# A change to a kernel

A Trainium2 kernel in Tile for eight cores. Each change is traced through the code before it is run; then its result is given, and at the end why.

## The inputs

From the reference program:

~~~python
D_MODEL = 1024
BATCH = 1
SEQ = 1024
DEPTH = 1
D_MIX = D_MODEL
HEAD_DIM = 64
D_ATTN = D_MIX // 2
D_CONV = D_MIX - D_ATTN
N_HEADS = D_ATTN // HEAD_DIM
N_KV_HEADS = 2
GQA_GROUP = N_HEADS // N_KV_HEADS
D_KV = N_KV_HEADS * HEAD_DIM
WINDOW = 128
BLOCK = WINDOW
CONV_WIDTH = 31
N_BUCKETS = 32
MAX_DISTANCE = 128
D_FF = 2816
FFN_CONV_WIDTH = 3
LN_EPS = 1e-5
DEEPNORM_ALPHA = (2.0 * DEPTH) ** 0.25
DEEPNORM_BETA = (8.0 * DEPTH) ** -0.25
Q_END = D_ATTN
K_END = Q_END + D_KV
V_END = K_END + D_KV
A_END = V_END + D_CONV
D_IN = A_END + D_CONV
kernel_name = "hybrid_swa_sink_conformer_convffn_deepnorm"
_first_inputs = setup_float32
_narrow_inputs = setup_float32
~~~

The reference program's inputs, by name, type and shape, before any split over the cores:

~~~text
x: bfloat16 [1, 1024, 1024]
w_in: bfloat16 [1, 1024, 1792]
b_in: bfloat16 [1, 1792]
attn_sinks: bfloat16 [1, 8]
rel_bias_table: bfloat16 [32, 8]
conv_dw_w: bfloat16 [1, 31, 512]
conv_dw_b: bfloat16 [1, 512]
conv_ln_g: bfloat16 [1, 512]
conv_ln_b: bfloat16 [1, 512]
attn_out_gain: bfloat16 [1, 512]
conv_out_gain: bfloat16 [1, 512]
w_out: bfloat16 [1, 1024, 1024]
b_out: bfloat16 [1, 1024]
ln1_g: bfloat16 [1, 1024]
ln1_b: bfloat16 [1, 1024]
w_up: bfloat16 [1, 1024, 5632]
ffn_dw_w: bfloat16 [1, 3, 5632]
ffn_dw_b: bfloat16 [1, 5632]
w_down: bfloat16 [1, 2816, 1024]
ln2_g: bfloat16 [1, 1024]
ln2_b: bfloat16 [1, 1024]
~~~

## The kernel

This version passes the check below.

~~~python
import math
import ml_dtypes
import numpy as np
import concourse.bass as bass
import concourse.tile as tile
from concourse import mybir
from concourse.kernels.custom_comms.operand import DstId, remote_transfer
from concourse.libnrt import (
    TRN2_NUM_CORES_PER_NODE,
    PhysicalAddress,
    get_dma_mask_from_physical,
    logical_to_physical_core_id,
)
BF = mybir.dt.bfloat16
F32 = mybir.dt.float32
ACT = mybir.ActivationFunctionType
ALU = mybir.AluOpType
AX = mybir.AxisListType.X
ALPHA = 2.0 ** 0.25
EPS = 1e-5
NEG = -1e30
NODE = TRN2_NUM_CORES_PER_NODE
def input_shard_spec():
    return {}
def _bucket(n):
    nf = np.maximum(n, 16).astype(np.float32)
    large = 16 + (np.log(nf / np.float32(16)) / np.float32(math.log(8.0)) * np.float32(16)).astype(np.int32)
    return np.where(n < 16, n, np.minimum(large, 31))
def _constants():
    bf = ml_dtypes.bfloat16
    eye = np.eye(128, dtype=np.float32)
    mats = np.concatenate([eye, eye[:, ::-1], np.tile(eye[0:32, 0:32], (4, 1))], axis=1).astype(bf)
    onehot = np.zeros((32, 128), np.float32)
    for e in range(128, 256):
        onehot[_bucket(np.array(255 - e)), e - 128] = 1.0
    flags = np.zeros((8, 8), np.float32)
    for r in range(8):
        flags[r, 0] = NEG if r == 0 else 0.0
        flags[r, 1] = 0.0 if r == 0 else 1.0
        flags[r, 2] = 1.0 - r % 2
        flags[r, 3] = r % 2
    return mats, onehot.astype(bf), flags
def _peer(arm, rank):
    node_logical = arm.logical - arm.logical % 8 + rank
    phys = logical_to_physical_core_id(node_logical % NODE, arm.node_id_4, trn_type="TRN2")
    me = arm.pa.phys % NODE
    return PhysicalAddress.from_phys(arm.pa.phys - me + phys), get_dma_mask_from_physical(me, phys)
def _take(mask, n, skip=0):
    bits = [e for e in range(16) if mask >> e & 1]
    skip = skip if skip >= 0 else len(bits) + skip
    assert len(bits) >= skip + n
    return sum(1 << e for e in bits[skip:skip + n])
def _bc(ap, dims):
    return bass.AP(tensor=ap.tensor, offset=ap.offset, ap=[list(ap.ap[0])] + [list(d) for d in dims])
def kernel(tc, ins, outs):
    from contextlib import ExitStack
    nc = tc.nc
    out = outs[0]
    out2 = out[0] if len(out.shape) == 3 else out
    x = ins["x"][0]
    w_in = ins["w_in"][0]
    w_out = ins["w_out"][0]
    w_up = ins["w_up"][0]
    w_down = ins["w_down"][0]
    b_in = ins["b_in"]
    vec = nc.vector
    act = nc.scalar
    pool = nc.gpsimd
    pe = nc.tensor
    sp = nc.sync
    ET = mybir.EngineType
    mats_np, onehot_np, flags_np = _constants()
    mats_d = nc.inline_tensor(mats_np, name="k_mats")
    onehot_d = nc.inline_tensor(onehot_np, name="k_onehot")
    flags_d = nc.inline_tensor(flags_np, name="k_flags")
    scratch = nc.dram_tensor("bias_scratch", [8, 384], BF)
    es = ExitStack()
    with es, nc.allow_non_contiguous_dma(reason="small parameter rows"):
        sb = es.enter_context(tc.sbuf_pool(name="sb", bufs=1))
        es.enter_context(tc.manual_schedule(engines={ET.PE, ET.DVE, ET.Activation, ET.Pool, ET.SP}))
        def T(shape, dt, name, **kw):
            return sb.tile(shape, dt, name=name, tag=name, **kw)
        eb_cm = tc.sbuf_pool(name="eb", bufs=1)
        eb = eb_cm.__enter__()
        w1_cm = tc.sbuf_pool(name="w1", bufs=1, side="right")
        w1 = w1_cm.__enter__()
        ps = es.enter_context(tc.psum_pool(name="ps", bufs=1))
        def E(shape, dt, name, **kw):
            return eb.tile(shape, dt, name=name, tag=name, **kw)
        def PS(shape, dt, name, b):
            return ps.tile(shape, dt, name=name, tag=f"b{b}", bufs=1)
        L = T([128, 8, 128], BF, "L")
        LH = T([128, 16], BF, "LH")
        R = T([128, 1024], BF, "R")
        wi = w_in.rearrange("(k p) n -> p k n", p=128)
        diag = E([128, 4, 32, 32], BF, "diag")
        xin = E([128, 2, 1024], BF, "xin")
        mats = T([128, 288], BF, "mats")
        ident = mats[:, 0:128]
        antid = mats[:, 128:256]
        id32 = mats[:, 256:288]
        wa = w1.tile([128, 8, 512], BF, name="wa", tag="wa")
        wg = w1.tile([128, 8, 512], BF, name="wg", tag="wg")
        wqkv = w1.tile([128, 8, 768], BF, name="wqkv", tag="wqkv")
        prow1 = E([128, 128], BF, "prow1")
        prowb = E([14, 128], BF, "prowb")
        prow2 = E([32, 128], BF, "prow2")
        prow3 = E([128, 128], BF, "prow3")
        onehot = E([32, 128], BF, "onehot")
        table = E([32, 8], BF, "table")
        flags = T([128, 8], F32, "flags")
        sink_b = T([128, 8], BF, "sink_b")
        bv = E([128, 128], BF, "bv")
        act.dma_start(out=wa[:, 0:4, 0:256], in_=wi[:, 0:4, 768:1024])
        pid_sp = sp.partition_id()
        c_sp = pid_sp % 2
        sp.dma_start(out=xin[:, 1, :], in_=x[bass.ds(pid_sp * 128, 128), :])
        p_sp = (pid_sp + 7) % 8
        sp.dma_start(out=xin[96:128, 0, :], in_=x[bass.ds(p_sp * 128 + 96, 32), :])
        sp.dma_start(out=wa[:, 4:8, 0:256], in_=wi[:, 4:8, 768:1024])
        sp.dma_start(out=wg[:, :, 0:256], in_=wi[:, :, 1280:1536])
        act.dma_start(out=mats[:], in_=mats_d[:, :])
        act.dma_start(out=table[:], in_=ins["rel_bias_table"][:, :])
        act.dma_start(out=onehot[:], in_=onehot_d[:, :])
        pool.dma_start(out=prow1[0:124, :], in_=ins["conv_dw_w"][0].rearrange("t (j c) -> (t j) c", c=128))
        rows1 = E([1, 512], BF, "rows1")
        act.dma_start(out=rows1[:, 0:512], in_=ins["conv_dw_b"][0:1, :])
        pool.dma_start(out=prowb[:], in_=b_in[0].rearrange("(r c) -> r c", c=128))
        pid_pl = pool.partition_id()
        pool.dma_start(out=flags[:], in_=flags_d[bass.ds(pid_pl, 1), :].to_broadcast([128, 8]))
        pool.dma_start(out=prow2[0:4, :], in_=ins["conv_ln_g"][0].rearrange("(r c) -> r c", c=128))
        pool.dma_start(out=prow2[4:8, :], in_=ins["conv_ln_b"][0].rearrange("(r c) -> r c", c=128))
        pool.dma_start(out=prow2[8:12, :].rearrange("j (v d) -> j v d", v=2),
                       in_=ins["attn_out_gain"][0].rearrange("(v j d) -> j v d", v=2, j=4))
        pool.dma_start(out=prow2[12:16, :], in_=ins["conv_out_gain"][0].rearrange("(r c) -> r c", c=128))
        pool.dma_start(out=prow2[16:24, :], in_=ins["ln1_g"][0].rearrange("(r c) -> r c", c=128))
        pool.dma_start(out=prow2[24:32, :], in_=ins["ln1_b"][0].rearrange("(r c) -> r c", c=128))
        pool.dma_start(out=sink_b[:], in_=ins["attn_sinks"][0:1, :].to_broadcast([128, 8]))
        pool.dma_start(out=bv[:], in_=b_in[0:1, 640:768].to_broadcast([128, 128]))
        zz = T([128, 128], BF, "zz")
        vec.memset(zz[:], 0.0)
        ones = T([128, 128], BF, "ones")
        vec.memset(ones[:], 1.0)
        o512 = T([128, 1], BF, "o512")
        vec.memset(o512[:], 1.0 / 512)
        mhalf = T([128, 1], F32, "mhalf")
        vec.memset(mhalf[:], -0.5)
        vrow = E([8, 384], BF, "vrow")
        vec.memset(vrow[:], NEG)
        def warm(n, b):
            d_ = PS([128, 128], F32, "warm", b)
            for _ in range(n):
                pe.matmul(d_[:], lhsT=zz[:], rhs=zz[:], start=True, stop=True)
        warm(34, 0)
        tabp = E([32, 8], BF, "tabp")
        vec.tensor_copy(tabp[:].rearrange("q (v p h) -> q v p h", v=2, p=2), table[:].rearrange("q (v h p) -> q v p h", v=2, p=2))
        vps = PS([8, 128], F32, "vps", 1)
        pe.matmul(vps[:], lhsT=tabp[:], rhs=onehot[:], start=True, stop=True)
        vec.tensor_copy(vrow[:, 128:256], vps[:])
        sp.dma_start(out=scratch[:, :], in_=vrow[:])
        sp.dma_start(out=wa[:, :, 256:512], in_=wi[:, :, 1024:1280])
        sp.dma_start(out=wg[:, :, 256:512], in_=wi[:, :, 1536:1792])
        brev = E([128, 8, 256], BF, "brev")
        sk = scratch[:, :]
        def load_qkv(c0, c1):
            sp.dma_start(out=wqkv[:, :, c0:c1], in_=wi[:, :, c0:c1])
        def load_bias(v_):
            sp.dma_start(out=brev[:, 4 * v_:4 * v_ + 4, :],
                         in_=bass.AP(tensor=sk.tensor, offset=sk.offset + 4 * v_ * 384, ap=[[1, 128], [384, 4], [1, 256]]))
        sp.dma_start(out=xin[0:96, 0, :], in_=x[bass.ds(p_sp * 128, 96), :])
        load_qkv(512, 768)
        load_qkv(0, 256)
        load_bias(0)
        load_qkv(256, 512)
        load_bias(1)
        wo = E([128, 8, 1024], BF, "wo")
        woa = w_out[0:512, :].rearrange("(v j p) n -> v p j n", v=2, p=64)
        bo = E([128, 1024], BF, "bo")
        sp.dma_start(out=bo[:], in_=ins["b_out"][0:1, :].to_broadcast([128, 1024]))
        sp.dma_start(out=wo[:, 4:8, :], in_=w_out[512:1024, :].rearrange("(k p) n -> p k n", p=128))
        sp.dma_start(out=wo[0:64, 0:4, :], in_=woa[0])
        sp.dma_start(out=wo[64:128, 0:4, :], in_=woa[1])
        wup = T([128, 2, 8, 1408], BF, "wup")
        wuv = w_up.rearrange("(k p) n -> p k n", p=128)
        def load_up(c0, c1, v_):
            return sp.dma_start(out=wup[:, v_, :, c0:c1], in_=wuv[:, :, bass.ds(c_sp * 1408 + 2816 * v_ + c0, c1 - c0)])
        load_up(0, 512, 0)
        load_up(0, 512, 1)
        load_up(512, 1024, 0)
        pt1 = PS([128, 124], BF, "pt1", 2)
        pe.transpose(pt1[:], prow1[0:124, :], ident[0:124, 0:124])
        ptb = PS([128, 14], BF, "ptb", 3)
        pe.transpose(ptb[:], prowb[:], ident[0:14, 0:14])
        dw = E([128, 4, 32, 2], BF, "dw")
        vec.memset(dw[:, :, 31, :], 0.0)
        h = E([128, 4, 160], BF, "h")
        vec.memset(h[:, :, 158:160], 0.0)
        for d in range(2):
            vec.tensor_scalar(out=dw[:, :, 0:31, d], in0=pt1[:].rearrange("p (t j) -> p j t", j=4), scalar1=0.5, scalar2=None, op0=ALU.mult)
        def build_diag(half):
            vec.tensor_tensor(out=_bc(diag[:, 2 * half:2 * half + 2], [[32, 64], [2, 16], [1, 2]]), in0=_bc(id32, [[0, 64], [2, 16], [1, 2]]),
                              in1=_bc(dw[:, 2 * half:2 * half + 2], [[2, 64], [0, 16], [1, 2]]), op=ALU.mult)
        for s in range(4):
            src = ins["ffn_dw_w"][0, s] if s < 3 else ins["ffn_dw_b"][0]
            for v_ in range(2):
                pool.dma_start(out=prow3[22 * s + 11 * v_:22 * s + 11 * v_ + 11, :],
                               in_=src.rearrange("(r c) -> r c", c=128)[bass.ds(pid_pl % 2 * 11 + 22 * v_, 11), :])
        xT = E([128, 8, 256], BF, "xT")
        for hf in range(2):
            tp = PS([128, 4, 128], BF, "tp", 4 + hf)
            for k in range(4):
                pe.transpose(tp[:, k, :], xin[:, 1, 512 * hf + 128 * k:512 * hf + 128 * k + 128], ident)
            (vec.tensor_copy if hf else act.copy)(xT[:, 4 * hf:4 * hf + 4, 128:256], tp[:])
        tp = PS([128, 8, 32], BF, "tp", 6)
        for k in range(8):
            pe.transpose(tp[:, k, :], xin[96:128, 0, 128 * k:128 * k + 128], ident[96:128, 96:128])
        vec.tensor_copy(xT[:, :, 96:128], tp[:])
        def x_rest():
            for hf in range(2):
                tp = PS([128, 4, 96], BF, "tp", 4 + hf)
                for k in range(4):
                    pe.transpose(tp[:, k, :], xin[0:96, 0, 512 * hf + 128 * k:512 * hf + 128 * k + 128], ident[0:96, 0:96])
                (vec.tensor_copy if hf else act.copy)(xT[:, 4 * hf:4 * hf + 4, 0:96], tp[:])
        build_diag(0)
        pc = T([128, 46], F32, "pc")
        vec.tensor_copy(pc[:, 0:14], ptb[:])
        hpc = T([128, 24], F32, "hpc")
        vec.tensor_scalar(out=hpc[:, 0:14], in0=pc[:, 0:14], scalar1=0.5, scalar2=None, op0=ALU.mult)
        bq8 = T([128, 4], F32, "bq8")
        vec.tensor_scalar(out=bq8[:], in0=pc[:, 0:4], scalar1=0.125, scalar2=None, op0=ALU.mult)
        build_diag(1)
        def ag(j, wt, nm_, b):
            p_ = PS([128, 158], F32, nm_, b)
            for k in range(8):
                pe.matmul(p_[:], lhsT=wt[:, k, 128 * j:128 * j + 128], rhs=xT[:, k, 98:256], start=k == 0, stop=k == 7)
            return p_
        def av_of(j, ap_):
            av = eb.tile([128, 158], F32, name="av", tag="av", bufs=4)
            vec.tensor_scalar(out=av[:], in0=ap_[:], scalar1=pc[:, 6 + j:7 + j], scalar2=None, op0=ALU.add)
            return av
        def th_of(j, gp_):
            th = eb.tile([128, 158], F32, name="th", tag="th", bufs=2)
            act.activation(th[:], gp_[:], ACT.Tanh, bias=hpc[:, 10 + j:11 + j], scale=0.5)
            return th
        def hmul(j, av, th):
            vec.scalar_tensor_tensor(out=h[:, j, 0:158], in0=th[:], scalar=1.0, in1=av[:], op0=ALU.add, op1=ALU.mult)
            vec.tensor_scalar(out=h[:, j, 0:30], in0=h[:, j, 0:30], scalar1=flags[:, 1:2], scalar2=None, op0=ALU.mult)
        cvb = E([128, 4, 4, 131], BF, "cvb")
        def conv(u):
            cvp = [PS([128, 2, 131], F32, "cvp", ((6, 7, 0, 1), (7, 2, 3, 4))[u][i]) for i in range(4)]
            for jj in range(2):
                j = 2 * u + jj
                for m in range(8):
                    for i in range(4):
                        p = slice(32 * i, 32 * i + 32)
                        pe.matmul(cvp[i][:, jj, :], lhsT=diag[p, j, 4 * m:4 * m + 4, :], rhs=h[p, j, 4 * m:4 * m + 131],
                                  start=m == 0, stop=m == 7, skip_group_check=True)
            for i in range(4):
                (act.copy if i % 2 else vec.tensor_copy)(cvb[:, i, 2 * u:2 * u + 2, :], cvp[i][:])
        def conv_sum(u):
            for c in range(4):
                for i in range(4):
                    for j in (2 * u, 2 * u + 1):
                        pe.matmul(cv[:, 128 * j + 32 * i:128 * j + 32 * i + 32], lhsT=cvb[:, i, j, c:c + 128], rhs=ident[:, 32 * c:32 * c + 32],
                                  start=False, stop=c == 3, skip_group_check=True)
        def rstd_of(name, var_ap, parts=128, eps=EPS):
            r_ = T([parts, 1], F32, name)
            v_ = T([parts, 1], F32, name + "_v")
            vec.tensor_scalar(out=v_[:], in0=var_ap, scalar1=eps, scalar2=None, op0=ALU.add)
            pool.tensor_tensor(out=r_[:], in0=v_[:], in1=mhalf[0:parts, :], op=ALU.pow)
            return r_
        a0 = av_of(0, ag(0, wa, "ap_", 0))
        a1 = av_of(1, ag(1, wa, "ap_", 1))
        hmul(0, a0, th_of(0, ag(0, wg, "gp_", 2)))
        hmul(1, a1, th_of(1, ag(1, wg, "gp_", 3)))
        a2 = av_of(2, ag(2, wa, "ap_", 4))
        a3 = av_of(3, ag(3, wa, "ap_", 5))
        conv(0)
        g_ = ag(2, wg, "gp_", 2)
        x_rest()
        hmul(2, a2, th_of(2, g_))
        hmul(3, a3, th_of(3, ag(3, wg, "gp_", 3)))
        pt2 = PS([128, 32], BF, "pt2", 0)
        pe.transpose(pt2[:], prow2[:], ident[0:32, 0:32])
        vec.tensor_copy(pc[:, 14:46], pt2[:])
        vec.tensor_scalar(out=hpc[:, 14:22], in0=pc[:, 14:22], scalar1=0.5, scalar2=None, op0=ALU.mult)
        gA = T([128, 4], F32, "gA")
        vec.tensor_copy(gA[:].rearrange("q (p h) -> q p h", p=2), pc[:, 22:26].rearrange("q (h p) -> q p h", p=2))
        PERM = (0, 2, 1, 3)
        kp = PS([128, 256], F32, "kp", 1)
        for k in range(8):
            pe.matmul(kp[:], lhsT=wqkv[:, k, 512:640], rhs=xT[:, k, :], start=k == 0, stop=k == 7)
        kT = T([128, 256], BF, "kT")
        vec.tensor_scalar(out=kT[:], in0=kp[:], scalar1=pc[:, 4:5], scalar2=None, op0=ALU.add)
        vec.memset(kT[:, 0:1], 0.0)
        kS = T([128, 256], BF, "kS")
        vec.tensor_copy(kS[0:64, :], kT[64:128, :])
        vec.tensor_copy(kS[64:128, :], kT[0:64, :])
        qT = T([128, 4, 128], BF, "qT")
        S = []
        def q_of(kv):
            qp = PS([128, 2, 128], F32, "qp", 6)
            for j in range(2):
                for k in range(8):
                    pe.matmul(qp[:, j, :], lhsT=wqkv[:, k, 256 * kv + 128 * j:256 * kv + 128 * j + 128], rhs=xT[:, k, 128:256], start=k == 0, stop=k == 7)
            return qp
        def q_evac(kv, qp):
            for j in range(2):
                c = slice(2 * kv + j, 2 * kv + j + 1)
                if kv:
                    vec.tensor_scalar(out=qT[:, 2 * kv + j, :], in0=qp[:, j, :], scalar1=0.125, scalar2=bq8[:, c], op0=ALU.mult, op1=ALU.add)
                else:
                    act.activation(qT[:, 2 * kv + j, :], qp[:, j, :], ACT.Identity, bias=bq8[:, c], scale=0.125)
        def s_bias(kv):
            for u in range(2):
                s_ = PS([128, 2, 256], F32, "S", 2 * kv + u)
                S.append(s_)
                pe.matmul(s_[:], lhsT=antid, rhs=brev[:, 4 * kv + 2 * u:4 * kv + 2 * u + 2, :], start=True, stop=False, skip_group_check=True)
        def mask_bias(kv):
            hs = slice(4 * kv, 4 * kv + 4)
            vec.tensor_scalar(out=brev[:, hs, 1:128], in0=brev[:, hs, 1:128], scalar1=flags[:, 0:1], scalar2=None, op0=ALU.add)
            vec.tensor_copy(brev[:, hs, 0].rearrange("q (p h) -> q p h", p=2), sink_b[:, hs].rearrange("q (h p) -> q p h", p=2))
        def s_of(kv):
            for j in (0, 2, 1, 3):
                hd = 4 * kv + PERM[j]
                p0 = 64 * (hd % 2)
                pe.matmul(S[2 * kv + j // 2][:, j % 2, :], lhsT=qT[p0:p0 + 64, hd // 2, :], rhs=(kT if kv == hd % 2 else kS)[p0:p0 + 64, :],
                          start=False, stop=True, skip_group_check=True)
        nm = T([128, 8], F32, "nm")
        den = T([128, 8], F32, "den")
        rden = T([128, 8], F32, "rden")
        P = E([128, 8, 256], BF, "P")
        PT = E([128, 2, 2, 512], BF, "PT")
        def smax(g_):
            gs = slice(2 * g_, 2 * g_ + 2)
            vec.tensor_reduce(out=nm[:, gs], in_=S[g_][:], axis=AX, op=ALU.max, negate=True)
            for j in range(2):
                hd = 2 * g_ + j
                act.activation(P[:, hd, :], S[g_][:, j, :], ACT.Exp, bias=nm[:, hd:hd + 1], accum_out=den[:, hd:hd + 1])
        def recip(kv):
            hs = slice(4 * kv, 4 * kv + 4)
            vec.reciprocal(rden[:, hs], den[:, hs])
        def normalise(hd, on_act):
            if on_act == 2:
                pool.tensor_scalar(out=P[:, hd, :], in0=P[:, hd, :], scalar1=rden[:, hd:hd + 1], scalar2=None, op0=ALU.mult)
            elif on_act:
                act.activation(P[:, hd, :], P[:, hd, :], ACT.Copy, scale=rden[:, hd:hd + 1])
            else:
                vec.tensor_scalar(out=P[:, hd, :], in0=P[:, hd, :], scalar1=rden[:, hd:hd + 1], scalar2=None, op0=ALU.mult)
        def pt_t(kv):
            r = []
            for kt in range(2):
                pt = PS([128, 4, 128], BF, "pt", 2 * kv + kt)
                r.append(pt)
                for j in range(4):
                    pe.transpose(pt[:, j, :], P[:, 4 * kv + j, 128 * kt:128 * kt + 128], ident)
            return r
        def pt_e(kv, pt):
            act.copy(PT[:, kv, 0, :], pt[0][:].rearrange("p j q -> p (j q)"))
            vec.tensor_copy(PT[:, kv, 1, :], pt[1][:].rearrange("p j q -> p (j q)"))
        cn = E([128, 512], BF, "cn")
        cts = []
        def ct_of(hf):
            cs = slice(256 * hf, 256 * hf + 256)
            vec.tensor_scalar(out=cn[:, cs], in0=cv[:, cs], scalar1=mv[:, 0:1], scalar2=rs[:], op0=ALU.subtract, op1=ALU.mult)
            ct = PS([128, 2, 128], BF, "ct", (4, 7)[hf])
            cts.append(ct)
            for j in range(2):
                pe.transpose(ct[:, j, :], cn[:, 256 * hf + 128 * j:256 * hf + 128 * j + 128], ident)
        def ot_of(kv):
            for kt in range(2):
                pe.matmul(OT[64 * kv:64 * kv + 64, :], lhsT=v[:, kt, 64 * kv:64 * kv + 64], rhs=PT[:, kv, kt, :], start=kt == 0, stop=kt == 1)
        v = T([128, 2, 128], BF, "v")
        def v_of(blk):
            for k in range(8):
                pe.matmul(vp[:, blk, :], lhsT=xT[:, k, 128 * blk:128 * blk + 128], rhs=wqkv[:, k, 640:768], start=k == 0, stop=k == 7)
        xb = E([128, 1024], F32, "xb")
        pool.tensor_scalar(out=xb[:], in0=xin[:, 1, :], scalar1=ALPHA, scalar2=None, op0=ALU.mult)
        conv(1)
        q_evac(0, q_of(0))
        mask_bias(0)
        cv = PS([128, 512], F32, "cv", 5)
        pe.matmul(cv[:], lhsT=ones[0:1, :], rhs=rows1[:, 0:512], start=True, stop=False, skip_group_check=True)
        conv_sum(0)
        s_bias(0)
        s_of(0)
        pool.tensor_tensor(out=xb[:], in0=xb[:], in1=bo[:], op=ALU.add)
        mask_bias(1)
        smax(0)
        qp1 = q_of(1)
        smax(1)
        q_evac(1, qp1)
        conv_sum(1)
        st = T([128, 6], F32, "st")
        vec.bn_stats(st[:], cv[:])
        mv = T([128, 2], F32, "mv")
        vec.bn_aggr(mv[:], st[:])
        rs = rstd_of("rs_c", mv[:, 1:2])
        s_bias(1)
        s_of(1)
        vp = PS([128, 2, 128], F32, "vp", 6)
        v_of(0)
        recip(0)
        normalise(0, True)
        normalise(1, True)
        normalise(2, 2)
        normalise(3, 2)
        smax(2)
        ct_of(0)
        v_of(1)
        zt = E([128, 4, 128], F32, "zt")
        tz = E([128, 4, 128], F32, "tz")
        ztg = E([128, 4, 128], F32, "ztg")
        ygc = E([128, 4, 128], BF, "ygc")
        yTf = E([128, 2, 128], F32, "yTf")
        yTc = E([128, 4, 128], BF, "yTc")
        sqc = E([128, 4, 128], BF, "sqc")
        def zt_of(hf):
            hh = slice(2 * hf, 2 * hf + 2)
            for j in range(2 * hf, 2 * hf + 2):
                if hf:
                    act.activation(zt[:, j, :], cts[hf][:, j - 2 * hf, :], ACT.Identity, scale=hpc[:, 14 + j:15 + j], bias=hpc[:, 18 + j:19 + j])
                else:
                    vec.tensor_scalar(out=zt[:, j, :], in0=cts[hf][:, j - 2 * hf, :], scalar1=hpc[:, 14 + j:15 + j], scalar2=hpc[:, 18 + j:19 + j],
                                      op0=ALU.mult, op1=ALU.add)
            pool.tensor_tensor(out=ztg[:, hh, :], in0=zt[:, hh, :], in1=_bc(pc[:, 26 + 2 * hf:28 + 2 * hf], [[1, 2], [0, 128]]), op=ALU.mult)
        smax(3)
        ct_of(1)
        zt_of(0)
        act.activation(tz[:, 0:2, :], zt[:, 0:2, :], ACT.Tanh)
        pool.tensor_tensor(out=yTf[:], in0=tz[:, 0:2, :], in1=zt[:, 0:2, :], op=ALU.mult)
        pool.tensor_tensor(out=yTc[:, 0:2, :], in0=yTf[:], in1=zt[:, 0:2, :], op=ALU.add)
        OT = PS([128, 512], F32, "OT", 5)
        pt = pt_t(0)
        warm(10, 4)
        act.copy(PT[:, 0, 0, :], pt[0][:].rearrange("p j q -> p (j q)"))
        oc = [PS([128, 512], F32, "oc", u) for u in range(2)]
        ssx = PS([128, 2], F32, "ssx", 4)
        def out_of(o, y, k0, u, js=range(4)):
            for j in js:
                pe.matmul(o[u][:], lhsT=y[:, j, :], rhs=wo[:, k0 + (j if k0 else PERM[j]), 512 * u:512 * u + 512], start=j == 0, stop=j == 3)
        def ss_of(y, c):
            for j in range(4):
                pe.matmul(ssx[:, c:c + 1], lhsT=y[:, j, :], rhs=o512[:], start=j == 0, stop=j == 3)
        def silu_t(hf):
            hh = slice(2 * hf, 2 * hf + 2)
            act.activation(tz[:, hh, :], zt[:, hh, :], ACT.Tanh)
        def silu_v(hf):
            hh = slice(2 * hf, 2 * hf + 2)
            vec.scalar_tensor_tensor(out=ygc[:, hh, :], in0=tz[:, hh, :], scalar=1.0, in1=ztg[:, hh, :], op0=ALU.add, op1=ALU.mult)
            if hf:
                vec.scalar_tensor_tensor(out=yTc[:, hh, :], in0=tz[:, hh, :], scalar=1.0, in1=zt[:, hh, :], op0=ALU.add, op1=ALU.mult)
        zt_of(1)
        recip(1)
        for hd in range(4, 8):
            normalise(hd, False)
        silu_t(1)
        silu_v(0)
        vec.tensor_copy(PT[:, 0, 1, :], pt[1][:].rearrange("p j q -> p (j q)"))
        for blk in range(2):
            vec.tensor_tensor(out=v[:, blk, :], in0=vp[:, blk, :], in1=bv[:], op=ALU.add)
        vec.memset(v[0:1, 0, :], 0.0)
        pt = pt_t(1)
        out_of(oc, ygc, 4, 0, (0, 1))
        out_of(oc, ygc, 4, 1, (0, 1))
        pt_e(1, pt)
        ot_of(0)
        ot_of(1)
        silu_v(1)
        for hf in range(2):
            act.activation(sqc[:, 2 * hf:2 * hf + 2, :], yTc[:, 2 * hf:2 * hf + 2, :], ACT.Square)
        w1_cm.__exit__(None, None, None)
        w2 = es.enter_context(tc.sbuf_pool(name="w2", bufs=1, side="right", reuse_waits="tile"))
        G = w2.tile([128, 8, 1024], BF, name="G", tag="G")
        shared = [L[:], LH[:], R[:], G[:]]
        cc = es.enter_context(tc.collective(replica_groups=[list(range(8))], shared_outs=shared, sems=7))
        sems = cc.sems
        yTa = E([128, 4, 128], BF, "yTa")
        sqa = E([128, 4, 128], BF, "sqa")
        OTv = OT[:].rearrange("p (j q) -> p j q", j=4)
        oa = [PS([128, 512], F32, "oa", 2 + u) for u in range(2)]
        out_of(oc, ygc, 4, 0, (2, 3))
        ss_of(sqc, 0)
        out_of(oc, ygc, 4, 1, (2, 3))
        vec.tensor_tensor(out=yTa[:], in0=OTv, in1=_bc(gA[:], [[1, 4], [0, 128]]), op=ALU.mult)
        act.activation(sqa[:], OTv, ACT.Square)
        r_ = E([128, 1024], F32, "r_")
        st1 = T([128, 2, 6], F32, "st1")
        rc = rstd_of("rms_c", ssx[:, 0:1])
        out_of(oa, yTa, 0, 0, (0,))
        ss_of(sqa, 1)
        out_of(oa, yTa, 0, 0, (1, 2, 3))
        out_of(oa, yTa, 0, 1)
        warm(60, 7)
        def base(u):
            us = slice(512 * u, 512 * u + 512)
            vec.scalar_tensor_tensor(out=r_[:, us], in0=oc[u][:], scalar=rc[:], in1=xb[:, us], op0=ALU.mult, op1=ALU.add)
        ra = rstd_of("rms_a", ssx[:, 1:2])
        base(0)
        base(1)
        for u in range(2):
            us = slice(512 * u, 512 * u + 512)
            vec.scalar_tensor_tensor(out=r_[:, us], in0=oa[u][:], scalar=ra[:], in1=r_[:, us], op0=ALU.mult, op1=ALU.add)
        for u in range(2):
            vec.bn_stats(st1[:, u, :], r_[:, 512 * u:512 * u + 512])
        mv1 = T([128, 2], F32, "mv1")
        vec.bn_aggr(mv1[:], st1[:])
        rs1 = rstd_of("rs_1", mv1[:, 1:2])
        xn = T([128, 1024], BF, "xn")
        x1T = T([128, 8, 128], BF, "x1T")
        nmr = T([128, 1], F32, "nmr")
        vec.scalar_tensor_tensor(out=nmr[:], in0=mv1[:, 0:1], scalar=-1.0, in1=rs1[:], op0=ALU.mult, op1=ALU.mult)
        xts = [PS([128, 5 - 2 * u, 128], BF, "xt", (5, 4)[u]) for u in range(2)]
        act.activation(xn[:, 640:1024], r_[:, 640:1024], ACT.Identity, scale=rs1[:], bias=nmr[:])
        vec.tensor_scalar(out=xn[:, 0:640], in0=r_[:, 0:640], scalar1=mv1[:, 0:1], scalar2=rs1[:], op0=ALU.subtract, op1=ALU.mult)
        for k in range(8):
            pe.transpose(xts[k // 5][:, k % 5, :], xn[:, 128 * k:128 * k + 128], ident)
        warm(12, 7)
        for k in range(8):
            if k >= 5:
                act.activation(x1T[:, k, :], xts[1][:, k - 5, :], ACT.Identity, bias=pc[:, 38 + k:39 + k], scale=pc[:, 30 + k:31 + k])
            else:
                vec.tensor_scalar(out=x1T[:, k, :], in0=xts[0][:, k, :], scalar1=pc[:, 30 + k:31 + k], scalar2=pc[:, 38 + k:39 + k],
                                  op0=ALU.mult, op1=ALU.add)
        x1h = T([128, 8, 2], BF, "x1h")
        halo_copy = vec.tensor_copy(x1h[:], x1T[:, :, 126:128])
        pt3 = PS([128, 88], BF, "pt3", 1)
        pe.transpose(pt3[:], prow3[0:88, :], ident[0:88, 0:88])
        fc = T([128, 88], F32, "fc")
        fcv = fc[:].rearrange("p (s v j) -> p s v j", s=4, v=2)
        ptv = pt3[:].rearrange("p (s v j) -> p s v j", s=4, v=2)
        vec.tensor_copy(fcv[:, :, 0, :], ptv[:, :, 0, :])
        vec.tensor_scalar(out=fcv[:, :, 1, :], in0=ptv[:, :, 1, :], scalar1=1.0 / ALPHA, scalar2=None, op0=ALU.mult)
        junk = T([128, 1], F32, "junk")
        act.activation(junk[:], o512[:], ACT.Silu)
        eb_cm.__exit__(None, None, None)
        lb = es.enter_context(tc.sbuf_pool(name="lb", bufs=1, reuse_waits="tile"))
        wdn = lb.tile([128, 11, 1024], BF, name="wdn", tag="wdn")
        d0 = load_up(512, 1024, 1)
        tc.add_manual_dep(d0.ins, halo_copy.ins.name, mybir.DependencyInfo(mybir.DependencyClass.Sync, mybir.DependencyReason.DATA),
                          reason="weights after the exchange")
        for k0 in (0, 3):
            sp.dma_start(out=wdn[:, k0:k0 + 3, :], in_=w_down[bass.ds(c_sp * 1408 + 128 * k0, 384), :].rearrange("(k p) n -> p k n", p=128))
        load_up(1024, 1408, 0)
        load_up(1024, 1408, 1)
        sp.dma_start(out=wdn[:, 6:11, :], in_=w_down[bass.ds(c_sp * 1408 + 768, 640), :].rearrange("(k p) n -> p k n", p=128))
        rows_ = []
        for nm_, key in (("g2", "ln2_g"), ("b2", "ln2_b")):
            t_ = lb.tile([128, 1024], BF, name=nm_, tag=nm_)
            sp.dma_start(out=t_[:], in_=ins[key][0:1, :].to_broadcast([128, 1024]))
            rows_.append(t_)
        g2, b2 = rows_
        def xfer(arm, rank, sem, src, dst, n, skip=0, mask=None):
            pa, ok = _peer(arm, rank)
            return remote_transfer(dst_ids=[DstId(rid=pa.rid, pnc=pa.pnc)], dma_engine_mask=_take(ok if mask is None else mask, n, skip),
                                   remote_sem=sem.sem, src=src, dst=dst)
        NX = 12
        for arm in tc.SwitchCoreId([ET.Pool], n=4 * NODE):
            r = arm.logical % 8
            cc.remote_dma_fused([xfer(arm, r ^ 1, sems[0], x1T[:], L[:], NX)])
            if r % 2:
                src = x1h[:].rearrange("p k t -> p (k t)") if r < 7 else zz[:, 0:16]
                cc.remote_dma_fused([xfer(arm, (r + 1 + d) % 8, sems[1], src, LH[:], 2, 2 * d - 4) for d in range(2)])
        X = lb.tile([128, 8, 260], BF, name="X", tag="X")
        vec.tensor_copy(X[:, :, 132:260], x1T[:])
        cc.wait_inc(sems[1], 2, acquire=[LH[:]])
        cc.wait_inc(sems[0], NX, acquire=[L[:]])
        NE = 5
        UB = (2, 3, 4, 6, 5)
        order = [(j, v_) for j in range(11) for v_ in range(2)]
        U = {}
        for i in range(NE):
            j, v_ = order[i]
            U[i] = PS([128, 260], F32, "up", UB[i % 5])
            for k in range(8):
                pe.matmul(U[i][:, 132:260], lhsT=wup[:, v_, k, 128 * j:128 * j + 128], rhs=x1T[:, k, :], start=k == 0, stop=k == 7)
        hm = lb.tile([128, 2, 8, 2], F32, name="hm", tag="hm")
        LHv = LH[:].rearrange("p (k t) -> p k t", k=8)
        vec.tensor_scalar(out=hm[:, 0], in0=x1h[:], scalar1=flags[:, 2:3], scalar2=None, op0=ALU.mult)
        vec.tensor_copy(X[:, :, 2:130], L[:])
        vec.tensor_scalar(out=hm[:, 1], in0=L[:, :, 126:128], scalar1=flags[:, 3:4], scalar2=None, op0=ALU.mult)
        vec.scalar_tensor_tensor(out=X[:, :, 0:2], in0=LHv, scalar=flags[:, 3:4], in1=hm[:, 0], op0=ALU.mult, op1=ALU.add)
        vec.scalar_tensor_tensor(out=X[:, :, 130:132], in0=LHv, scalar=flags[:, 2:3], in1=hm[:, 1], op0=ALU.mult, op1=ALU.add)
        hT = lb.tile([128, 11, 256], BF, name="hT", tag="hT")
        def up(i):
            j, v_ = order[i]
            if i < NE:
                p_ = U[i]
                for k in range(8):
                    pe.matmul(p_[:, 0:132], lhsT=wup[:, v_, k, 128 * j:128 * j + 128], rhs=X[:, k, 0:132], start=k == 0, stop=k == 7)
            else:
                p_ = PS([128, 260], F32, "up", UB[i % 5])
                for k in range(8):
                    pe.matmul(p_[:], lhsT=wup[:, v_, k, 128 * j:128 * j + 128], rhs=X[:, k, :], start=k == 0, stop=k == 7)
            return p_[:].rearrange("p (b t) -> p b t", b=2)
        def w(s, v_, j):
            c = 22 * s + 11 * v_ + j
            return fc[:, c:c + 1]
        def gate_a(pd):
            j, a_ = pd
            sg = lb.tile([128, 256], F32, name="sg", tag="sg", bufs=2)
            act.activation(sg[:], a_[0][:].rearrange("p b t -> p (b t)"), ACT.Silu)
            pd.append(sg)
        def gate_v(pd):
            j, a_, sg = pd
            vec.tensor_tensor(out=hT[:, j, :], in0=sg[:], in1=a_[1][:].rearrange("p b t -> p (b t)"), op=ALU.mult)
        def act_pair(j, pg, pu, pend):
            a_ = [lb.tile([128, 2, 128], F32, name="acc", tag="acc", bufs=6) for _ in range(2)]
            pv = (pg, pu)
            def first(v_):
                act.activation(a_[v_][:], pv[v_][:, :, 2:130], ACT.Identity, bias=w(3, v_, j), scale=w(2, v_, j))
            def tap(s, v_):
                vec.scalar_tensor_tensor(out=a_[v_][:], in0=pv[v_][:, :, s:s + 128], scalar=w(s, v_, j), in1=a_[v_][:], op0=ALU.mult, op1=ALU.add)
            first(0)
            if pend is not None:
                gate_a(pend)
            first(1)
            tap(1, 0)
            if pend is not None:
                gate_v(pend)
            tap(0, 0)
            tap(1, 1)
            tap(0, 1)
            return [j, a_]
        def down(d_, blk, j, c0, n):
            pe.matmul(d_[:, 0:n], lhsT=hT[:, j, 128 * blk:128 * blk + 128], rhs=wdn[:, j, c0:c0 + n], start=j == 0, stop=j == 10 and blk == 0)
        dp = [PS([128, 512], F32, "dp", u) for u in range(2)]
        do = [PS([128, 512], F32, "do", 7)]
        cols = ((0, 512), (512, 256), (768, 256))
        def down_p(j):
            for u in range(2):
                down(dp[u], 0, j, 512 * u, 512)
        pend = None
        for j in range(11):
            pg = up(2 * j)
            pu = up(2 * j + 1)
            pend = act_pair(j, pg, pu, pend)
            if j >= 3:
                down_p(j - 3)
        gate_a(pend)
        gate_v(pend)
        down_p(8)
        for j in range(9):
            down(do[0], 1, j, 0, 512)
        down_p(9)
        down(do[0], 1, 9, 0, 512)
        down_p(10)
        do += [PS([128, 256], F32, "do", b) for b in (4, 6)]
        part = lb.tile([128, 1024], BF, name="part", tag="part")
        act.copy(part[:, 0:512], dp[0][:])
        vec.tensor_copy(part[:, 512:1024], dp[1][:])
        for arm in tc.SwitchCoreId([ET.Pool], n=4 * NODE):
            r = arm.logical % 8
            cc.remote_dma_fused([xfer(arm, r ^ 1, sems[2], part[:], R[:], 16)])
        down(do[0], 1, 10, 0, 512)
        cc.wait_inc(sems[2], 16, acquire=[R[:]])
        def add_x(q):
            c0, n = cols[q]
            for k in range(c0 // 128, (c0 + n) // 128):
                pe.matmul(do[q][:, 128 * k - c0:128 * k - c0 + 128], lhsT=x1T[:, k, :], rhs=ident, start=False, stop=False)
        def add_r(q):
            c0, n = cols[q]
            pe.matmul(do[q][:, 0:n], lhsT=ident, rhs=R[:, c0:c0 + n], start=False, stop=True)
        for j in range(11):
            down(do[1], 1, j, 512, 256)
        for j in range(5):
            down(do[2], 1, j, 768, 256)
        for q in range(3):
            add_x(q)
        add_r(0)
        add_r(1)
        for j in range(5, 11):
            down(do[2], 1, j, 768, 256)
        add_r(2)
        s2 = lb.tile([128, 4, 6], F32, name="s2", tag="s2")
        yq = [do[0][:, 0:256], do[0][:, 256:512], do[1][:], do[2][:]]
        for q in range(4):
            vec.bn_stats(s2[:, q, :], yq[q])
        m2 = lb.tile([128, 2], F32, name="m2", tag="m2")
        vec.bn_aggr(m2[:], s2[:])
        t2 = lb.tile([128, 1024], F32, name="t2", tag="t2")
        o2 = lb.tile([128, 1024], BF, name="o2", tag="o2")
        ov = out2.rearrange("(r p) n -> p r n", p=128)
        qs = [slice(256 * q, 256 * q + 256) for q in range(4)]
        rs2 = rstd_of("rs_2", m2[:, 1:2], eps=EPS / ALPHA ** 2)
        def centre(q):
            vec.scalar_tensor_tensor(out=t2[:, qs[q]], in0=yq[q], scalar=m2[:, 0:1], in1=g2[:, qs[q]], op0=ALU.subtract, op1=ALU.mult)
        def scale_(q):
            vec.scalar_tensor_tensor(out=o2[:, qs[q]], in0=t2[:, qs[q]], scalar=rs2[:], in1=b2[:, qs[q]], op0=ALU.mult, op1=ALU.add)
        centre(0)
        centre(1)
        scale_(0)
        scale_(1)
        for q in (2, 3):
            centre(q)
            scale_(q)
        for arm in tc.SwitchCoreId([ET.Pool], n=4 * NODE):
            r = arm.logical % 8
            for q in range(4 if r else 0):
                us = slice(256 * q, 256 * q + 256)
                cc.remote_dma_fused([xfer(arm, 0, sems[3 + q], o2[:, us], G[:, r, us], 16 if r < 4 else 8)])
        for arm in tc.SwitchCoreId([ET.Pool, ET.SP], n=4 * NODE):
            if arm.logical % 8 == 0:
                for q in range(4):
                    us = slice(256 * q, 256 * q + 256)
                    if q % 2 == 0:
                        u2 = slice(256 * q, 256 * q + 512)
                        sp.dma_start(out=ov[:, 0, u2], in_=o2[:, u2])
                    cc.wait_inc(sems[3 + q], 80, acquire=[G[:, :, us]])
                    sp.dma_start(out=ov[:, 1:8, us], in_=G[:, 1:8, us])
~~~

## The check

Each version is built for the chip and then run in the instruction-level simulator with its race detector on. The run must end, and the outputs must be finite and agree with the reference within bounds. A version can fail by a data race, a semaphore race, a deadlock, NaN or inf, wrong values, a read of memory that it has not written, or a refusal by the build. The simulator fills memory that was never written with NaN and refuses most reads of bytes that still belong to an earlier tile. Tile gives a tile its slot at its first write; tiles of one tag take their slots in the order in which the code first writes them, while other ready work may be reordered; a deadlock over slots is found when the kernel is built. The race detector takes semaphore waits and drains, with what follows from them, as order. Queue order serves between TensorE's matmuls and transposes, except in the row-tile case below; on another engine it does not order a compute instruction's write after an earlier compute instruction's read, whatever the distance. It also counts as data races, when nothing orders them, two engines on one PSUM bank and 32-partition quadrant, reads included; two matmuls from different row tiles of one tiling mode into one bank and quadrant; and two Pool instructions in which different Q7 cores both read or both write the same 16 partitions, the cores being counted from each operand's start partition. A wait on an engine's compute instruction covers its earlier compute instructions. Most reads of SBUF or PSUM bytes last written under another tensor's name are refused, padding included.

## Change 1, to the kernel above

~~~diff
--- before.py
+++ after.py
@@ -123,7 +123,7 @@
         act.dma_start(out=table[:], in_=ins["rel_bias_table"][:, :])
         act.dma_start(out=onehot[:], in_=onehot_d[:, :])
         pool.dma_start(out=prow1[0:124, :], in_=ins["conv_dw_w"][0].rearrange("t (j c) -> (t j) c", c=128))
-        rows1 = E([1, 512], BF, "rows1")
+        rows1 = E([1, 1152], BF, "rows1")
         act.dma_start(out=rows1[:, 0:512], in_=ins["conv_dw_b"][0:1, :])
         pool.dma_start(out=prowb[:], in_=b_in[0].rearrange("(r c) -> r c", c=128))
         pid_pl = pool.partition_id()
@@ -136,6 +136,7 @@
         pool.dma_start(out=prow2[16:24, :], in_=ins["ln1_g"][0].rearrange("(r c) -> r c", c=128))
         pool.dma_start(out=prow2[24:32, :], in_=ins["ln1_b"][0].rearrange("(r c) -> r c", c=128))
         pool.dma_start(out=sink_b[:], in_=ins["attn_sinks"][0:1, :].to_broadcast([128, 8]))
+        pool.dma_start(out=rows1[:, 512:1152], in_=ins["ln1_b"][0:1, 0:640])
         pool.dma_start(out=bv[:], in_=b_in[0:1, 640:768].to_broadcast([128, 128]))
         zz = T([128, 128], BF, "zz")
         vec.memset(zz[:], 0.0)
@@ -180,6 +181,8 @@
         sp.dma_start(out=wo[:, 4:8, :], in_=w_out[512:1024, :].rearrange("(k p) n -> p k n", p=128))
         sp.dma_start(out=wo[0:64, 0:4, :], in_=woa[0])
         sp.dma_start(out=wo[64:128, 0:4, :], in_=woa[1])
+        g1 = E([128, 640], BF, "g1")
+        sp.dma_start(out=g1[:], in_=ins["ln1_g"][0:1, 0:640].to_broadcast([128, 640]))
         wup = T([128, 2, 8, 1408], BF, "wup")
         wuv = w_up.rearrange("(k p) n -> p k n", p=128)
         def load_up(c0, c1, v_):
@@ -266,9 +269,13 @@
         def rstd_of(name, var_ap, parts=128, eps=EPS):
             r_ = T([parts, 1], F32, name)
             v_ = T([parts, 1], F32, name + "_v")
-            vec.tensor_scalar(out=v_[:], in0=var_ap, scalar1=eps, scalar2=None, op0=ALU.add)
-            pool.tensor_tensor(out=r_[:], in0=v_[:], in1=mhalf[0:parts, :], op=ALU.pow)
+            if eps:
+                vec.tensor_scalar(out=v_[:], in0=var_ap, scalar1=eps, scalar2=None, op0=ALU.add)
+                var_ap = v_[:]
+            pool.tensor_tensor(out=r_[:], in0=var_ap, in1=mhalf[0:parts, :], op=ALU.pow)
             return r_
+        def add_eps(st_, n, eps):
+            vec.tensor_scalar(out=st_, in0=st_, scalar1=n * eps, scalar2=None, op0=ALU.add)
         a0 = av_of(0, ag(0, wa, "ap_", 0))
         a1 = av_of(1, ag(1, wa, "ap_", 1))
         hmul(0, a0, th_of(0, ag(0, wg, "gp_", 2)))
@@ -503,25 +510,35 @@
             vec.scalar_tensor_tensor(out=r_[:, us], in0=oa[u][:], scalar=ra[:], in1=r_[:, us], op0=ALU.mult, op1=ALU.add)
         for u in range(2):
             vec.bn_stats(st1[:, u, :], r_[:, 512 * u:512 * u + 512])
+            if u == 0:
+                add_eps(st1[:, 0, 2:3], 1024, EPS)
         mv1 = T([128, 2], F32, "mv1")
         vec.bn_aggr(mv1[:], st1[:])
-        rs1 = rstd_of("rs_1", mv1[:, 1:2])
+        xt0 = PS([128, 4, 128], F32, "xt", 5)
+        xt1 = PS([128, 128], F32, "xt", 4)
+        xt2 = PS([128, 3, 128], BF, "xt", 6)
+        for k in range(5):
+            pe.matmul(xt0[:, k, :] if k < 4 else xt1[:], lhsT=rows1[:, 512 + 128 * k:640 + 128 * k], rhs=ones[0:1, :],
+                      start=k % 4 == 0, stop=False, skip_group_check=True)
+        xc = E([128, 640], F32, "xc")
+        rs1 = rstd_of("rs_1", mv1[:, 1:2], eps=0)
         xn = T([128, 1024], BF, "xn")
         x1T = T([128, 8, 128], BF, "x1T")
         nmr = T([128, 1], F32, "nmr")
+        vec.scalar_tensor_tensor(out=xc[:], in0=r_[:, 0:640], scalar=mv1[:, 0:1], in1=g1[:], op0=ALU.subtract, op1=ALU.mult)
         vec.scalar_tensor_tensor(out=nmr[:], in0=mv1[:, 0:1], scalar=-1.0, in1=rs1[:], op0=ALU.mult, op1=ALU.mult)
-        xts = [PS([128, 5 - 2 * u, 128], BF, "xt", (5, 4)[u]) for u in range(2)]
         act.activation(xn[:, 640:1024], r_[:, 640:1024], ACT.Identity, scale=rs1[:], bias=nmr[:])
-        vec.tensor_scalar(out=xn[:, 0:640], in0=r_[:, 0:640], scalar1=mv1[:, 0:1], scalar2=rs1[:], op0=ALU.subtract, op1=ALU.mult)
-        for k in range(8):
-            pe.transpose(xts[k // 5][:, k % 5, :], xn[:, 128 * k:128 * k + 128], ident)
+        vec.tensor_scalar(out=xn[:, 0:640], in0=xc[:], scalar1=rs1[:], scalar2=None, op0=ALU.mult)
+        for k in range(4):
+            pe.matmul(xt0[:, k, :], lhsT=xn[:, 128 * k:128 * k + 128], rhs=ident, start=False, stop=True, skip_group_check=True)
+        pe.matmul(xt1[:], lhsT=xn[:, 512:640], rhs=ident, start=False, stop=True, skip_group_check=True)
+        for k in range(5, 8):
+            pe.transpose(xt2[:, k - 5, :], xn[:, 128 * k:128 * k + 128], ident)
         warm(12, 7)
-        for k in range(8):
-            if k >= 5:
-                act.activation(x1T[:, k, :], xts[1][:, k - 5, :], ACT.Identity, bias=pc[:, 38 + k:39 + k], scale=pc[:, 30 + k:31 + k])
-            else:
-                vec.tensor_scalar(out=x1T[:, k, :], in0=xts[0][:, k, :], scalar1=pc[:, 30 + k:31 + k], scalar2=pc[:, 38 + k:39 + k],
-                                  op0=ALU.mult, op1=ALU.add)
+        for k in range(5, 8):
+            act.activation(x1T[:, k, :], xt2[:, k - 5, :], ACT.Identity, bias=pc[:, 38 + k:39 + k], scale=pc[:, 30 + k:31 + k])
+        vec.tensor_copy(x1T[:, 0:4, :], xt0[:])
+        vec.tensor_copy(x1T[:, 4, :], xt1[:])
         x1h = T([128, 8, 2], BF, "x1h")
         halo_copy = vec.tensor_copy(x1h[:], x1T[:, :, 126:128])
         pt3 = PS([128, 88], BF, "pt3", 1)
@@ -676,13 +693,15 @@
         yq = [do[0][:, 0:256], do[0][:, 256:512], do[1][:], do[2][:]]
         for q in range(4):
             vec.bn_stats(s2[:, q, :], yq[q])
+            if q == 1:
+                add_eps(s2[:, 0, 2:3], 1024, EPS / ALPHA ** 2)
         m2 = lb.tile([128, 2], F32, name="m2", tag="m2")
         vec.bn_aggr(m2[:], s2[:])
         t2 = lb.tile([128, 1024], F32, name="t2", tag="t2")
         o2 = lb.tile([128, 1024], BF, name="o2", tag="o2")
         ov = out2.rearrange("(r p) n -> p r n", p=128)
         qs = [slice(256 * q, 256 * q + 256) for q in range(4)]
-        rs2 = rstd_of("rs_2", m2[:, 1:2], eps=EPS / ALPHA ** 2)
+        rs2 = rstd_of("rs_2", m2[:, 1:2], eps=0)
         def centre(q):
             vec.scalar_tensor_tensor(out=t2[:, qs[q]], in0=yq[q], scalar=m2[:, 0:1], in1=g2[:, qs[q]], op0=ALU.subtract, op1=ALU.mult)
         def scale_(q):
@@ -699,12 +718,12 @@
             for q in range(4 if r else 0):
                 us = slice(256 * q, 256 * q + 256)
                 cc.remote_dma_fused([xfer(arm, 0, sems[3 + q], o2[:, us], G[:, r, us], 16 if r < 4 else 8)])
-        for arm in tc.SwitchCoreId([ET.Pool, ET.SP], n=4 * NODE):
+        for arm in tc.SwitchCoreId([ET.Pool, ET.SP, ET.Activation], n=4 * NODE):
             if arm.logical % 8 == 0:
+                act.dma_start(out=ov[:, 0, 512:1024], in_=o2[:, 512:1024])
                 for q in range(4):
                     us = slice(256 * q, 256 * q + 256)
-                    if q % 2 == 0:
-                        u2 = slice(256 * q, 256 * q + 512)
-                        sp.dma_start(out=ov[:, 0, u2], in_=o2[:, u2])
+                    if q == 0:
+                        sp.dma_start(out=ov[:, 0, 0:512], in_=o2[:, 0:512])
                     cc.wait_inc(sems[3 + q], 80, acquire=[G[:, :, us]])
                     sp.dma_start(out=ov[:, 1:8, us], in_=G[:, 1:8, us])
~~~

### Trace

1. The hunks in order.
 - `rows1` grows from [1,512] to [1,1152] in pool `eb`.
 - A Pool DMA loads `ln1_b[0:640]` into `rows1[:, 512:1152]`.
 - New `g1` [128,640] BF in `eb`, loaded by SP with a broadcast.
 - `rstd_of` skips its eps add when `eps` is 0; new `add_eps` edits a statistics field.
 - LayerNorm 1: eps goes into `st1[:, 0, 2:3]`; `xt0` (bank 5), `xt1` (bank 4) and `xt2` (bank 6) replace `xts` (banks 5 and 4); a K=1 bias matmul seeds five blocks; new `xc`; identity matmuls replace five transposes; the evacuation of these five blocks becomes plain copies.
 - LayerNorm 2: eps goes into `s2[:, 0, 2:3]`.
 - Final store: one half of core 0's own rows moves to the Activation queue, and `ET.Activation` joins the switch.

2. Space. Growth is 1280 (`rows1`) + 1280 (`g1`) + 2560 (`xc`) = 5120 bytes per partition. Pool `eb` comes to about 87 KB, `sb` to about 58 KB (`wup` is 45056 of it), and `w1` is 28672, so about 174 KB stands against the roughly 208 KiB the Trainium skill's SBUF page calls usable. `lb` later reuses `eb` bytes with `reuse_waits="tile"`, so `wdn`, whose 22528 bytes cover `rows1`, waits for that tile's last reader, a PE matmul ahead of `halo_copy`. The first `lb` DMAs sit on SP behind `d0`, which already depends on `halo_copy`; no cycle forms.

3. Who writes `rows1` before it is read? ACT writes columns 0 to 511 and Pool writes 512 to 1151. The lhsT slices for k=0, 2, 4 are 512:640, 768:896 and 1024:1152, so the last ends exactly at the tile's width. `g1` is written in full before `xc` reads it. Both sources are 1024 wide, as the existing `(r c)` loads of eight 128-wide rows show.

4. Banks and tags. `xt0` is 4·128·4 = 2048 bytes, exactly one bank. Tag b5 is first written by `cv`, then `OT`, then `xt0`, then `up` index 4. The readers of `OT` are `yTa` and `sqa`, both earlier. Tag b4 goes `ct`, `warm`, `ssx`, `xt1`, `up` index 2; `ssx` is read last by the add in `ra`, issued before `base(0)`. Tag b6 goes `vp`, `xt2`, `up` index 3; `vp` is read by the two `v` adds. Creation order equals first-write order on each tag, so could PE wait on something behind it? For their banks the bias matmuls need only DVE and ACT reads whose own inputs PE has already issued. Closed.

5. Accumulation flags. k=0 has start True on `xt0`, and the Trainium skill's PSUM page says this clears the bits of the whole bank over the written quadrants, here all four. k=1, 2, 3 have start False on columns 128–255, 256–383 and 384–511: bits are clear, so they overwrite and set. k=4 gives `4 % 4 == 0`, start True on `xt1` in its own bank. The later identity matmuls use start False and find the bits set, so they add. No second start falls in bank 5 between them. The three transposes clear bits only in bank 6.

6. Does the K=1 matmul next to K=128 matmuls in one bank make a row-tile conflict? Those are not two row tiles of one tiling mode: one spans the whole array height and the other starts at row 0. `cv` has the same pair, `ones[0:1, :]` against K=128 `conv_sum`. In addition, the second group waits for `xn`, which hangs on Pool and DVE work that the bias matmuls do not feed, so this order is the queue's alone; that suffices on TensorE here.

7. Arithmetic. The seed gives out[p,q] = `ln1_b`[128k+p]·1. The identity matmul gives out[p,q] = `xn`[q,128k+p]. `xn[:, 0:640]` now holds (r − mean)·g1·rs1, so the sum is the full LayerNorm for channels 0 to 639. k=5, 6, 7 keep `pc[:, 38+k]` and `pc[:, 30+k]` on ACT from `xt2[:, k-5]`. `x1T[:, 0:4]`, `[:, 4]` and `[:, 5:8]` cover all eight blocks. Gain before the bf16 rounding changes error only at that rounding's scale.

8. Eps. `add_eps` adds 1024·eps to field 2 of the first record. If a record holds count, mean, count·variance for two halves, the aggregate over 2·512 or 4·256 elements divides by 1024 and gains exactly eps. The Trainium skill does not say what the fields hold. If field 2 were a plain variance, weighted by its share of the elements (one quarter at most), the addition would be at most about 0.0026, small beside the variance of a normalised residual sum; so the values are not plainly endangered. The `(u == 0)` edit writes record 0 after its own `bn_stats`, and `bn_aggr` reads after both; Tile tracks these. `EPS / ALPHA ** 2` matches the former constant.

9. With eps=0, `rstd_of` reads `mv1[:, 1:2]` or `m2[:, 1:2]`, SBUF F32 [128,1], legal for Pool, with all operands at partition 0. The tiles `rs_1_v` and `rs_2_v` are now created and never written. Is that a failure? A slot is given at first write, so no read or release hangs on them; no printed line objects.

10. Operands and bank sharing. `xc` takes r_ F32, g1 BF and a [128,1] scalar, all SBUF from partition 0. The DVE copies read `xt0` and `xt1`, ACT reads `xt2`: three banks, so the two engines never share one here, and each read follows PE's last write to its tile. `warm(12, 7)` stays in bank 7. `halo_copy` reads x1T written by both engines, tracked.

11. Final store. ACT writes `ov[:, 0, 512:1024]`, SP writes columns 0 to 511 and rows 1 to 7: disjoint DRAM. ACT's DMA reads `o2`, last written by `scale_(3)`; a tracked dependency gives the wait. The loop keeps `wait_inc(sems[3 + q], 80)`: senders 1, 2, 3 give 48 and 4 to 7 give 32, total 80. ACT waits on nothing from peers, so no cycle appears. Adding an engine to the switch only makes it branch as SP does.

12. Weighing. No race, stale read or cycle was found. The riskiest new access is the chain of start False bias matmuls in bank 5, closed by `start=k % 4 == 0`, which clears the bank once before them and starts bank 4 separately. What remains is the statistics field layout and the ACT arm. The forecast is a pass.

Verdict before the run: it passes the check (chance of passing: 86 in 100).

### Result

The version passed the check.

## Why change 1 passed

A near version was refused by the build:

~~~text
AssertionError: tensor_scalar on nc.gpsimd: op0=add and op1=pow must each be one of bypass, add, subtract, mult, max, min, is_equal, is_gt, is_ge, is_le, is_lt, the Pool engine's TENSOR_SCALAR op set (neuron-cc: NCC_IXCG966 "Instruction engine check failed (Pool)"; a bit-vector op pair is a Vector-engine-only form there, NCC_IBIR766). not_equal and the bit-vector ops run on nc.vector.tensor_scalar; divide, pow, mod and abs_max on neither engine's tensor_scalar
~~~

From that version to this one (the hunks that bear on the fault; 7 others are left out):

~~~diff
--- before.py
+++ after.py
@@ -266,6 +269,12 @@
         def rstd_of(name, var_ap, parts=128, eps=EPS):
             r_ = T([parts, 1], F32, name)
-            pool.tensor_scalar(out=r_[:], in0=var_ap, scalar1=eps, scalar2=-0.5, op0=ALU.add, op1=ALU.pow)
+            v_ = T([parts, 1], F32, name + "_v")
+            if eps:
+                vec.tensor_scalar(out=v_[:], in0=var_ap, scalar1=eps, scalar2=None, op0=ALU.add)
+                var_ap = v_[:]
+            pool.tensor_tensor(out=r_[:], in0=var_ap, in1=mhalf[0:parts, :], op=ALU.pow)
             return r_
+        def add_eps(st_, n, eps):
+            vec.tensor_scalar(out=st_, in0=st_, scalar1=n * eps, scalar2=None, op0=ALU.add)
         a0 = av_of(0, ag(0, wa, "ap_", 0))
         a1 = av_of(1, ag(1, wa, "ap_", 1))
~~~

The riskiest edited place for the build is `rstd_of`. Eps leaves the helper for LayerNorm 1 and 2, yet the power must still run on Pool in a form it accepts. The line that keeps this right is `pool.tensor_tensor(out=r_[:], in0=var_ap, in1=mhalf[0:parts, :], op=ALU.pow)`: a two-tensor power whose exponent, -0.5, was written by `vec.memset(mhalf[:], -0.5)`. With `eps=0`, `var_ap` is `mv1[:, 1:2]` or `m2[:, 1:2]`, SBUF F32; otherwise the add runs first on the Vector engine.

The near version had `pool.tensor_scalar(..., op0=ALU.add, op1=ALU.pow)` there, and the message names that pair. The deciding rule comes from the message: Pool's tensor_scalar set holds add but not pow, and the Vector engine's tensor_scalar refuses pow too. The tensor_tensor form already stood in the kernel before the change; the change keeps it while rerouting its input.

The other delicate place is the seeded accumulation. By the PSUM page, a start clears the bits of the whole bank over the written quadrants. `start=k % 4 == 0` therefore clears bank 5 once, at k=0, and bank 4 at k=4. The later identity matmuls use `start=False`, so they add to the seed. The near version says nothing about that.

On a chip. No chip run of this version is shown, and a pass in the simulator leaves that open.

The trace in hindsight. The forecast was right. Steps 5 and 7 decided the values, and steps 4, 6 and 10 the order. Step 9 touches the near version's place but calls the operands "legal for Pool" by memory, dtype and partition only; it does not test the operation, which the message shows to be the point.

Step 4 is false where it says "Tag b5 is first written by `cv`": `tp` with `4 + hf` at hf=1, `ag(3, wa, "ap_", 5)` and the `x_rest` transposes come earlier. The conclusion stands, since `OT` is still the tile just before `xt0`.

Step 2 assumes where `wdn` lies over `rows1`; no address is printed. Step 8 guesses the record layout; the pass shows only that values stay within bounds. The pass settles that the never-written `rs_1_v` and `rs_2_v` are accepted.

To carry over. When a change reroutes a variance-to-rstd helper on Pool, check the operation against the instruction form as well as the operands: here Pool took pow in tensor_tensor, while the build refuses it in tensor_scalar.
